# A change to a kernel

A Trainium2 kernel in raw Bass. Each change is traced through the code before it is run; then its result is given, and at the end why.

## The inputs

From the reference program:

~~~python
D_MODEL = 1024
BATCH = 1
SEQ = 256
DEPTH = 2
GRID_W = 64
CTX_LEN = 256
N_MIXERS = 2
N_ATTN_LAYERS = (DEPTH + 1) // 2
N_HGRN_LAYERS = DEPTH // 2
EPS = 1e-6
HEAD_DIM = 64
N_HEADS = D_MODEL // HEAD_DIM
N_KV_HEADS = 4
GROUP = N_HEADS // N_KV_HEADS
WINDOW = 128
BLOCK = 128
ROPE_THETA = 10000.0
ATTN_IN_W = (N_HEADS + 2 * N_KV_HEADS) * HEAD_DIM
HG_EXPAND = 128
HG_HEADS = D_MODEL // HG_EXPAND
HG_DK = HG_EXPAND
HG_DV = D_MODEL // HG_HEADS
HG_DF = HG_HEADS * HG_DK
HG_CHUNK = 32
HG_SPLITS = [HG_DF, 2 * HG_DF, 3 * HG_DF, 3 * HG_DF + D_MODEL]
HG_IN_W = 3 * HG_DF + 2 * D_MODEL
D_FF = 2816
CONV_W = 3
DEPTH_2 = 1
DIL_GROUPS = ((128, 1), (512, 4), (2048, 16))
DIL_HEADS = 4
DIL_WIDTH = len(DIL_GROUPS) * DIL_HEADS * HEAD_DIM
DIL_OUT = DIL_HEADS * HEAD_DIM
SWA_Q_HEADS = 16
SWA_KV_HEADS = 2
SWA_REP = SWA_Q_HEADS // SWA_KV_HEADS
SWA_WINDOW = 128
SWA_Q_WIDTH = SWA_Q_HEADS * HEAD_DIM
SWA_KV_WIDTH = SWA_KV_HEADS * HEAD_DIM
ATTN_BLOCK = 128
TOP_K = 4
def setup_inputs(seed=0):
    out = dict(first_inputs(seed))
    for name, value in second_inputs(seed + 1).items():
        if name != "x":
            out[name + "_2"] = value
    return out
def setup_inputs(seed=0):
    import zlib
    import numpy as np
    out = dict(_drawn_inputs(seed))
    spreads = {}
    factors = {'attn_q_gain': 8.0,
     'attn_k_gain': 6.031,
     'attn_sink': 8.0,
     'ffn_conv_b': 3.255,
     'sinks_2': 4.396,
     'b_gate_2': 8.0,
     'b_up_2': 8.0,
     'b_down_2': 6.51,
     'ln2_b_2': 2.842,
     'hgrn_o_gain': 2.685,
     'hgrn_lb_logits': 2.745,
     'router_b_2': 3.153}
    for name, (base, spread) in spreads.items():
        noise = np.random.default_rng([zlib.crc32(name.encode()), seed]).standard_normal(out[name].shape)
        drawn = base * np.exp(spread * noise) if base else spread * noise
        out[name] = __import__('jax').numpy.asarray(drawn.astype(out[name].dtype))
    for name, factor in factors.items():
        out[name] = (out[name] * factor).astype(out[name].dtype)
    return out
~~~

## The kernel

This version passes the check below. Parts that the changes do not touch are left out, as marked.

~~~python
from contextlib import ExitStack
import numpy as np
import concourse.bass as bass
from concourse import mybir
ALU = mybir.AluOpType
ACT = mybir.ActivationFunctionType
AX = mybir.AxisListType.X
F32 = mybir.dt.float32
F32R = mybir.dt.float32r
I32 = mybir.dt.int32
U8 = mybir.dt.uint8
P = 128
D = 1024
KC = D // P
SEQ, CTX = 256, 256
TOK = SEQ + CTX
NT, XT = TOK // P, SEQ // P
HD = 64
FF = 2816
FC = FF // P
# ... lines 21 to 23 left out
E = 32
SLOTS = 64
UNIT = 4096
RING = 3
PASSES = -(-SEQ // SLOTS)
ITEMS = E * (PASSES - 1)
# ... lines 30 to 53 left out
def constants():
# ... lines 55 to 70 left out
    far = np.float32(1e33)
# ... lines 72 to 78 left out
    put("slot", np.tile(np.arange(SLOTS, dtype=np.float32), (P, 2)))
# ... lines 80 to 89 left out
def program(nc, a, out):
    with ExitStack() as ctx:
        def sb(name, shape, dt=F32):
            return ctx.enter_context(nc.sbuf_tensor(name, shape, dt))
        def sem(name):
            return ctx.enter_context(nc.semaphore(name))
        PS = [ctx.enter_context(nc.psum_tensor(f"bank{i}", [P, 512], F32)) for i in range(BANKS)]
        ring_at = -(-nc.sbuf_base // 32) * 32
        ring = sb("ring", [P, RING, UNIT])
        arena_at = -(-nc.sbuf_base // 32) * 32
        arena = sb("arena", [P, 80 * 256])
        xr_at = -(-nc.sbuf_base // 32) * 32
        xr = sb("xr", [P, NT, D])
        hT_at = -(-nc.sbuf_base // 32) * 32
        hT = sb("hT", [P, KC, TOK])
        gb_at = -(-nc.sbuf_base // 32) * 32
# ... lines 106 to 111 left out
        last_sums = sb("last_sums", [P, 4, TOK])
# ... lines 113 to 124 left out
        last_e = sb("last_e", [P, 4, SEQ])
        def C(name, lo=0, n=None):
            at, w = CONST[name]
            return const[:, at + lo:at + lo + (w if n is None else n)]
        def COL(name, lo=0, n=None):
            at, w = COLS[name]
            return cols[:, at + lo:at + lo + (w if n is None else n)]
        def ROW(name, lo=0, n=None):
# ... lines 133 to 135 left out
        def region(at, *shape):
            n = int(np.prod(shape))
            assert at + n <= 80 * 256, (at, n)
            v = arena[:, at:at + n]
            if len(shape) == 1:
                return v
            names = "abcd"[:len(shape)]
            return v.rearrange(f"p ({' '.join(names)}) -> p {' '.join(names)}",
                               **{k: s for k, s in zip(names, shape)})
# ... lines 145 to 179 left out
        qx_high = high_low("qx_high", [P, KC, TOK], arena_at + 4 * 7168)
        qx_low = high_low("qx_low", [P, KC, TOK], hT_at)
        qw_high = [high_low(f"qw_high{j}", [P, KC, 256], arena_at + 4 * (11264 + 2048 * j)) for j in range(3)]
        Q_BLOCKS = (2, 0, 1)
        Q_HALVES = [(("qkv", b), z) for b in Q_BLOCKS for z in range(2)]
        o_high = high_low("o_high", [P, KC, TOK], arena_at + 4 * 11264)
        o_low = high_low("o_low", [P, KC, TOK], hT_at)
        wo_high = [high_low("wo_high0", [P, KC, 256], arena_at + 4 * 17408),
                   high_low("wo_high1", [P, KC, 256], spare_at),
                   high_low("wo_high2", [P, KC, 256], arena_at + 4 * 7168),
                   high_low("wo_high3", [P, KC, 256], arena_at + 4 * 9216)]
        WO_HALVES = [(("wo0", b), z) for b in range(2) for z in range(2)]
        diag = rope[:, :, :, :, :].rearrange("p w i t c -> p (w i t c)").rearrange("p (t c) -> p t c", t=NT)
        o1_high = high_low("o1_high", [P, KC, SEQ], hT_at)
        o1_low = high_low("o1_low", [P, KC, SEQ], hT_at + 4 * KC * SEQ)
        wo1_high = [high_low(f"wo1_high{j}", [P, KC, 256], at) for j, at in enumerate(
            (arena_at + 4 * 8192, arena_at + 4 * 10240, xr_at + 4 * XT * D, gb_at + 4 * 2 * D))]
        WO1_HALVES = [(("wo1", b), z) for b in range(2) for z in range(2)]
        x2_high = high_low("x2_high", [P, KC, SEQ], hT_at)
        x2_low = high_low("x2_low", [P, KC, SEQ], hT_at + 4 * KC * SEQ)
        w2_first = [high_low("w2_first0", [P, KC, 256], gb_at + 4 * 2 * D),
                    high_low("w2_first1", [P, KC, 256], spare_at)]
        w2_ring = [high_low(f"w2_high{j}", [P, KC, 256], arena_at + 4 * (14336 + 2048 * j)) for j in range(3)]
        SPLIT2 = [("w2", u, z) for u in range(11) for z in range(2)] + [("pa", 0, 0)] + [
            ("pb", b, z) for b in range(2) for z in range(2)]
        PA, PB = 22, 23
        G0 = 14
        pa_high = high_low("pa_high", [P, 2, D], arena_at + 4 * (14336 + 2048 * (PA % 3)))
        wo2_high = [high_low(f"wo2_high{j}", [P, KC, 256], arena_at + 4 * at)
                    for j, at in enumerate((0, 2048, 4096, 12288))]
        keys_low = high_low("keys_low", [P, KC, 256], arena_at + 4 * 11520)
# ... lines 211 to 213 left out
        oB_high = high_low("oB_high", [P, KC, SEQ], xr_at + 4 * XT * D)
        oB_low = high_low("oB_low", [P, KC, SEQ], spare_at)
        m_high = high_low("m_high", [P, KC, SEQ], arena_at + 4 * 9472)
        m_low = high_low("m_low", [P, KC, SEQ], arena_at + 4 * 7424)
        rq = region(0, HG, SEQ)
        rv = region(2048, NT, D)
        rg = region(6144, XT, D)
        rk = region(8192, 4, TOK)
# ... lines 222 to 228 left out
        ro = region(17920, XT, D)
# ... lines 230 to 233 left out
        bK = region(6656, 2, SEQ)
        bv = region(7168, XT, P)
        ga = region(7424, 8, SEQ)
        gb2 = region(9472, 8, SEQ)
        wide_p = nc.alloc_sbuf_tensor_at("wide_p", [P, 2, 6 * SEQ], F32, offset=modp_at)
# ... lines 239 to 248 stand in the diff
        um = region(M0 + 1536, 512)
        sg = region(M0 + 2048, 512)
# ... lines 251 to 257 stand in the diff
        selgT = region(M0 + 6144, 2, XT, P)
        table = region(M0 + 6656, E + 2, 6)
        cur = region(M0 + 6860, 2, 6)
        lgx = region(M0 + 6872, 2, 40)
        top = region(M0 + 6952, 2, 8)
        pick = region(M0 + 6968, 2, 40)
        gate = region(M0 + 7048, 2, E)
        chosen = region(M0 + 7112, 2, E)
        rank = region(M0 + 7176, 3, E)
        extra = region(M0 + 7272, 2, E)
        far = region(M0 + 7336, 3, ITEMS + 2)
        fari = region(M0 + 7630, ITEMS + 2).bitcast(I32)
        npairs = region(M0 + 7728, 1).bitcast(I32)
        tst = region(M0 + 7730, 16)
# ... lines 272 to 278 stand in the diff
        group, reader, nth = {}, [], []
        seen = {"act": 0, "dve": 0}
        def add(key, who):
            assert key not in group, key
            group[key] = len(reader)
# ... lines 284 to 290 left out
        def colblock(w, lo, n):
            return w.rearrange("(k p) n -> p k n", p=P)[:, :, lo:lo + n]
        def ring_col(s, lo, n):
            return ring[:, s, :].rearrange("p (k n) -> p k n", k=KC)[:, :, lo:lo + n]
        def ring_row(s, n):
            return ring[:, s, 0:n * D].rearrange("p (k n) -> p k n", k=n)
        def col_unit(key, w, lo, n=512):
            stream(key, (lambda s: ring_col(s, 0, n), colblock(w, lo, n)))
# ... lines 299 to 316 left out
        def plan_ada2(l, blk):
            if blk not in G_BLOCKS:
                add(("adat", l, blk), "dve")
            for row, v in gate_slots(l, blk):
                add(("adag", l, blk, row), "dve")
        ALL, XS = range(NT), range(XT)
# ... lines 323 to 327 left out
        for t in range(NT):
            for h in range(2):
                add(("turn", "a0", t, h), "dve" if h else "act")
# ... lines 331 to 527 left out
        for key in unit_no:
# ... lines 529 to 532 left out
            elif key[0] == "down":
                last = key[2] == (FC + 3) // 4 - 1
# ... lines 535 to 566 left out
        slot_of, before_load, landed = [], [], []
        cnt, owner, order = [0] * RING, [None] * RING, list(range(RING))
        names = list(unit_no)
        for n, (key, pieces) in enumerate(zip(names, units)):
# ... lines 571 to 578 left out
            before_load.append(owner[s])
            owner[s] = unit_done[n]
            if key[0] == "up":
                owner[RING - 1] = ("psum_ready", group[unit_end[key]] + 1)
            if key == HG_UNITS[-1]:
                owner[RING - 1] = ("psum_ready", group[("ro", 1, 0, 1)] + 1)
            cnt[s] += 16 * len(pieces)
            landed.append((s, cnt[s]))
        unit_landed = [sem(f"unit_landed{i}") for i in range(RING)]
        units_used = sem("units_used")
        psum_ready = sem("psum_ready")
# ... lines 590 to 602 left out
        SEM = {"psum_ready": psum_ready, "units_used": units_used, "w_low": w_low_v}
# ... lines 604 to 627 left out
            sem("gate_logs"), sem("kdec_ready"), sem("diff_ready"), sem("exp_ready"), sem("qk_scaled"))
        last_exp, last_scaled = sem("last_exp"), sem("last_scaled")
        sums_ready, kexp_ready = sem("running_sums_ready"), sem("keys_decay_ready")
        kd_turned, lb_ready, exp_lb = (
            sem("kdec_turned"), sem("lb_ready"), sem("lb_exp"))
        x2_ready, y_ready, route_ready, rank_ready = (
# ... lines 634 to 640 stand in the diff
        gg_ready, gu_ready, hm_ready, sg_ready, hh_ready = (
            sem("gate_closed"), sem("up_closed"), sem("hm_ready"), sem("sg_ready"), sem("hidden_ready"))
        ht_ready, hhT_ready, gd_ready, yg_ready, sums_closed = (
            sem("hiddent_closed"), sem("hhT_ready"), sem("down_closed"), sem("yg_ready"), sem("token_sums_closed"))
        y_runs_ready, gates_ready, gate_closed_t, gateT_ready, bd_landed = (
# ... lines 646 to 652 left out
        def helpers(eng, own, name):
            count, got, last = {}, {}, [-1]
            def do(ins, s=own, n=1):
                count[s.name] = count.get(s.name, 0) + n
                ins.then_inc(s, n)
                eng.wait_ge(s, count[s.name])
# ... lines 659 to 664 left out
            def take(key):
                g = group[key]
                assert reader[g] == name and g > last[0], key
                last[0] = g
                eng.wait_ge(psum_ready, g + 1)
                return PS[g % BANKS]
            def pe_past(key):
# ... lines 672 to 706 stand in the diff
            return eng.value_load(npairs[0:1, 0:1], min_val=0, max_val=ITEMS // 2)
        def further(eng, n, body):
            with eng.If(n > 0):
                with eng.Fori(0, n) as p:
                    body(p)
# ... lines 712 to 724 stand in the diff
                sp.dma_start(out[0, t * P:(t + 1) * P, :], xr[:, t, :]).then_inc(stored, 16)
            sp.wait_ge(stored, 32)
        def low_part(eng, l, fc, g, then):
            s = slot_of[unit_no[("up", l, fc // 2)]]
            raw = ring[:, s, :].rearrange("p (k g i c) -> p k g i c", k=KC, g=2, i=2)[:, :, g, fc % 2, :]
# ... lines 730 to 732 left out
        def _(pool):
            def log_differences(d, b, n):
# ... lines 735 to 738 left out
                pool.tensor_tensor(o, v, v[:, :, :, ref:ref + 1].broadcast_to((P, 4, SEQ // (2 * h), 2 * h)),
                                   ALU.subtract).then_inc(diff_ready, 1)
            pool.wait_ge(psum_ready, group[unit_end[HG_UNITS[-1]]] + 1)
# ... lines 742 to 756 left out
        def _(sp):
            def tokens():
                sp.dma_start(xr[:, 0:XT, :], a["x"][0].rearrange("(t p) d -> p t d", p=P)).then_inc(x_landed, 16)
                sp.dma_start(xr[:, XT:NT, :], a["ctx"][0].rearrange("(t p) d -> p t d", p=P)).then_inc(ctx_landed, 16)
# ... lines 761 to 769 left out
            def gate_biases():
                for g in range(2):
                    sec = a["ada_b"][0][(2 + 3 * g) * D:(3 + 3 * g) * D]
                    for row in (2 * g, 2 * g + 1):
                        sp.dma_start(gb[:, row, :], sec.partition_broadcast(P)).then_inc(rows_landed, 16)
# ... lines 775 to 777 left out
            for n, pieces in enumerate(units):
                for load in early.get(n, ()):
                    load()
                if before_load[n]:
                    sp.wait_ge(SEM[before_load[n][0]], before_load[n][1])
                    if before_load[n][0] == "w_low":
                        sp.wait_ge(w_low, before_load[n][1])
                if n == unit_no[("w2", 4)]:
                    sp.wait_ge(psum_ready, group[("first2", 1, 1)] + 1)
                    for i, name in enumerate(("ln1_g_2", "ln1_b_2", "ln2_g_2", "ln2_b_2")):
                        sp.dma_start(gb[:, i, :], a[name][0].partition_broadcast(P)).then_inc(ln_landed, 16)
                if n == unit_no[("wo2", 1)]:
                    sp.wait_ge(psum_ready, group[("pa", 3)] + 1)
                    sp.dma_start(down_bias, a["b_down_2"][0]).then_inc(bd_landed, 16)
                for dst, src in pieces:
                    sp.dma_start(dst(slot_of[n]), src).then_inc(unit_landed[slot_of[n]], 16)
                if n == unit_no[("ada", 1, 4)]:
                    sp.wait_ge(gates_read, 1)
                    for g, row in ((0, 0), (1, 1)):
                        sec = a["ada_b"][1][(2 + 3 * g) * D:(3 + 3 * g) * D]
                        sp.dma_start(gb[:, row, :], sec.partition_broadcast(P)).then_inc(rows_landed, 16)
            moe_sync(sp)
        @block.tensor
        def _(pe):
# ... lines 802 to 810 left out
            closed = [0]
            def close(ins, key):
                assert group[key] == closed[0], (key, group[key], closed[0])
                closed[0] += 1
                ins.then_inc(psum_ready, 1)
# ... lines 816 to 847 left out
            def turn(tag, tiles, src, ready, chunks=KC):
# ... lines 849 to 858 left out
            def pair(tag, v):
                await_next(xn_ready, 2)
                for q in range(4):
                    key = ("pair", tag, v, q)
                    ps = bank(key)
                    for c in range(2):
                        k = 2 * q + c
                        for t in range(2 * v, 2 * v + 2):
                            m = mm(ps[:, c * SEQ + t % 2 * P:c * SEQ + t % 2 * P + P], xr[:, t, k * P:(k + 1) * P],
                                   diag[:, t, :], True, True)
                    close(m, key)
# ... lines 870 to 877 left out
            def project_split(name, b, t, highs, hi_x, lo_x, low_ready):
                s = unit((name, b))
                for z in range(2):
                    j = 2 * b + z
                    pe.wait_ge(low_ready, j + 1)
                    hi, lo = highs[j], hw_low[:, s, :, 256 * z:256 * z + 256]
                    three_pass((name, b, t), z, [(k, *p) for k in range(KC) for p in ((hi, hi_x), (hi, lo_x), (lo, hi_x))],
                               t, z == 1)
            def ffn(l, T):
# ... lines 887 to 906 left out
                def down(u, t, h):
                    n, s = min(4, FC - 4 * u), slot_of[unit_no["down", l, u]]
                    ps = bank(("down", l, t, h))
                    for i in range(n):
                        k = 4 * u + i
                        tok, col = slice(t * P, (t + 1) * P), slice(h * 512, (h + 1) * 512)
                        if u == 0:
                            m = mm(ps[:, :], hid[l][:, k, tok], ring_row(s, n)[:, i, col], k == 0, False)
                            continue
                        x_hi, w_hi = hid_high[l][:, u % 2, i, tok], down_high[u % 2][:, i, col]
                        mm(ps[:, :], x_hi, w_hi, False, False)
                        mm(ps[:, :], hid_low[l][:, k, tok], w_hi, False, False)
                        m = mm(ps[:, :], x_hi, down_low[:, s, i, col], False, k == FC - 1)
                    if 4 * u + n == FC:
                        close(m, ("down", l, t, h))
                    return m
# ... lines 923 to 928 left out
                last = (FC + 3) // 4 - 1
# ... lines 930 to 956 left out
            def first_turn(t):
                turn("a0", (t,), lambda t: xn4[:, t, :], lambda t: await_next(xn_ready))
# ... lines 959 to 965 left out
            def q_half(j):
                key, z = Q_HALVES[j]
                s = unit(key)
                hi, lo = qw_high[j % 3], hw_low[:, s, :, 256 * z:256 * z + 256]
# ... lines 970 to 1004 left out
            def scores(t, g):
                tok = slice(t * P, (t + 1) * P)
                lo = 0 if t < XT else SEQ
                ps = [bank(("score", t, g, r)) for r in range(4 if t < XT else 2)]
                for r in range(4):
                    half = slice(64 * (r % 2), 64 * (r % 2) + 64)
# ... lines 1011 to 1052 left out
            for j, (key, z) in enumerate(HALVES):
# ... lines 1054 to 1059 left out
                hi, lo = half_buffer(j), hw_low[:, s, :, 256 * z:256 * z + 256]
# ... lines 1061 to 1095 left out
            for d in range(2):
                late = 1 - d
                for b in range(2):
# ... lines 1099 to 1119 left out
                    pe.wait_ge(freed["dve"], nth[group["lev", d, b, NL - 1, 1]])
                    pe.wait_ge(freed["act"], nth[group["lev", d, b, NL, 0]])
# ... lines 1122 to 1147 left out
            def in2_block(j, i, ps, chunks=range(KC)):
                hi, lo = high2(j), hw_low[:, unit(("w2", j // 2)), :, 256 * (j % 2):256 * (j % 2) + 256]
# ... lines 1150 to 1154 left out
            def in2_values(j, ps):
                hi, lo = high2(j), hw_low[:, unit(("w2", j // 2)), :, 256 * (j % 2):256 * (j % 2) + 256]
# ... lines 1157 to 1162 left out
            first = [(j, i, bank(("first2", j, i))) for j in range(2) for i in range(2)]
            for half in range(2):
                if half:
                    turn_x2(*DOWN[1][3])
                pe.wait_ge(x2_low_ready, 2 * half + 2)
# ... lines 1168 to 1198 left out
            def scores2(u):
                kind, t, w = u
# ... lines 1201 to 1204 left out
                for m, e, z in ((2 * pair + z, e, z) for pair, e, z in turns):
                    row, at = banks[m][e]
                    half = slice(64 * z, 64 * z + 64)
# ... lines 1208 to 1214 left out
            def weighted2(i):
                u = U2[i]
                kind, t, w = u
# ... lines 1218 to 1261 left out
            for q in range(4):
# ... lines 1263 to 1265 left out
                hi, lo = high2(PB + q), hw_low[:, s, :, 256 * (q % 2):256 * (q % 2) + 256]
# ... lines 1267 to 1272 left out
            def mixed_out(b, t):
# ... lines 1274 to 1276 left out
                for z in range(2):
                    pe.wait_ge(wo2_low_ready, 2 * b + z + 1)
                    hi, lo = wo2_high[2 * b + z], hw_low[:, s, :, 256 * z:256 * z + 256]
                    parts = [(k, *p) for k in range(KC) for p in ((hi, m_high), (hi, m_low), (lo, m_high))]
# ... lines 1281 to 1286 left out
            def keep_clock(ps, n, at=0):
                for _ in range(n):
                    mm(ps[:, at:at + 384], ident, const[:, 0:384], True, True)
            def turn_y(t):
                if t:
                    keep_clock(bank(("turn", "y2", t, 0)), 3)
                for h in range(2):
                    await_next(y_ready)
                    ps = bank(("turn", "y2", t, h))
                    for i in range(4):
                        m = pe.transpose(ps[:, i * P:(i + 1) * P], xr[:, t, (4 * h + i) * P:(4 * h + i + 1) * P], ident)
                    close(m, ("turn", "y2", t, h))
            def logits(t, ps):
                await_next(hT_ready)
                for k in range(KC):
                    m = mm(ps[:, t * E:(t + 1) * E], hT[:, k, t * P:(t + 1) * P], rw[:, k, :], k == 0, k == KC - 1)
# ... lines 1303 to 1309 left out
            ps = bank(("route",))
            logits(0, ps)
            turn_y(1)
            close(logits(1, ps), ("route",))
# ... lines 1314 to 1322 left out
            BG, BU = PS[0], PS[1]
            BX, BS = PS[2:4], PS[2]
            BH, BD = BG, BU
# ... lines 1326 to 1329 left out
                        m = mm(BX[k // 4][:, k % 4 * P:(k % 4 + 1) * P], y_runs[:, t, k, :], sel[:, t, :],
                               t == 0, t == 1)
                m.then_inc(gx_ready, 1)
            def turn_sel():
                for q in range(2):
# ... lines 1335 to 1369 stand in the diff
                pe.wait_ge(gateT_ready, 1)
                pe.wait_ge(bd_landed, 16)
                for t in XS:
# ... lines 1373 to 1384 stand in the diff
                    combine(1)
# ... lines 1386 to 1402 stand in the diff
            gather()
            pe.wait_ge(gates_ready, 1)
# ... lines 1405 to 1417 stand in the diff
                gather()
# ... lines 1419 to 1437 stand in the diff
            F = freed["act"]
            def ada(l, blk):
                ps = take(("adap", l, blk))
                do(act.activation(modp[:, ada_turn[l, blk], :], ps[:, :], ACT.Copy), F)
                signal(modp_ready)
            def std(n, width, eps="eps6"):
                await_next(ss_ready)
                do(act.activation(stat[:, n:n + width], stat[:, n:n + width], ACT.Sqrt, bias=C(eps)[:, 0:1],
                                  scale=1.0 / {1: D, 4: HD, 64: HD, 8: P}[width]), std_ready)
            def square_sum(t):
                await_next(res_ready)
                do(act.activation(xn[:, 1, :], xr[:, t, :], ACT.Square, accum_out=stat[:, t:t + 1]))
                do(act.activation(stat[:, t:t + 1], stat[:, t:t + 1], ACT.Sqrt, bias=C("eps6")[:, 0:1], scale=1.0 / D),
                   std_ready)
            lows = {}
            def split_pair(tag, v, l, i, high, high_sem, low_sem):
                tok = slice(v * SEQ, (v + 1) * SEQ)
                for q in range(4):
                    n = lows[low_sem.name] = lows.get(low_sem.name, -1) + 1
                    if q % 2 == 0:
                        ps = take(("pair", tag, v, q))
                        if n >= 2:
                            act.wait_ge(low_sem, n - 1)
                        for c in range(2):
                            k, cut = 2 * q + c, slice(c * SEQ, (c + 1) * SEQ)
                            do(act.activation(modp[:, 0, cut], ps[:, cut], ACT.Identity,
                                              bias=modT[:, l, 24 * i + k, v:v + 1], scale=coef[:, l, i, k, v:v + 1]),
# ... lines 1465 to 1485 left out
            def weights_high(l, fc):
                s, count = landed[unit_no[("up", l, fc // 2)]]
# ... lines 1488 to 1494 left out
                raw = ring[:, s, :].rearrange("p (k g i c) -> p k g i c", k=KC, g=2, i=2)
                for g in range(2):
                    do(act.activation(w_split[fc % 2][:, 0, :, g, :], raw[:, :, g, fc % 2, :], ACT.Copy), w_high)
            def ffn(l, T):
# ... lines 1499 to 1516 left out
                for u in range(1, (FC + 3) // 4):
                    m = min(4, FC - 4 * u)
                    if u >= 3:
                        act.wait_ge(units_used, unit_done[unit_no[("down", l, u - 2)]][1])
# ... lines 1521 to 1552 left out
            for t in ALL:
# ... lines 1554 to 1556 left out
                for k in range(4):
                    do(act.activation(hT[:, k, tok], ps[:, k * P:(k + 1) * P], ACT.Identity,
                                      bias=modT[:, 0, k, v:v + 1], scale=coef[:, 0, 0, k, v:v + 1]),
# ... lines 1560 to 1705 left out
            def context_decay(d, b):
                await_next(sums_ready)
                for i in range(4):
                    do(act.activation(kdec(d, b)[:, i, :], kdec(d, b)[:, i, :], ACT.Exp,
                                      bias=b_last(d, b)[:, i:i + 1], scale=-1.0),
# ... lines 1711 to 1719 left out
            def take_level(d, b, n):
# ... lines 1721 to 1725 left out
                for t in XS:
                    ps = take(("lev", d, b, n, t))[:, :].rearrange("p (i c) -> p i c", i=4)
                    act.wait_ge(freed["dve"], nth[group["lev", d, b, -1, t]])
# ... lines 1729 to 1733 left out
            def head_squares(b, t):
                act.wait_ge(freed["dve"], nth[group["ro", 1, b, t]])
# ... lines 1736 to 1950 left out
            def take_item(i):
# ... lines 1952 to 1954 left out
                act.wait_ge(gd_ready, i + 1)
                act.activation(yg[:, :], PS[1][:, :], ACT.Copy).then_inc(yg_ready, 1)
            def pair(p, last=False):
                i = 2 * p
                gate_sigmoid(i)
                act.wait_ge(gt_ready, p + 1)
                take_sel()
                take_item(i)
                gate_sigmoid(i + 1)
                if not last:
                    act.wait_ge(gx_ready, p + 2)
                    take_gather()
                take_item(i + 1)
# ... lines 1968 to 1993 left out
        def _(dve):
# ... lines 1995 to 2582 left out
            do(TT(gate[:, :, :], gate[:, :, :], chosen[:, :, :], ALU.mult))
            do(dve.tensor_reduce(tst[:, 2:4], gate[:, :, :], AX, ALU.add))
            do(dve.reciprocal(tst[:, 2:4], tst[:, 2:4]))
            do(TT(gate[:, :, :], gate[:, :, :], tst[:, 2:4].unsqueeze(2).broadcast_to((P, 2, E)), ALU.mult), gates_ready)
            for j, v in enumerate((chosen, gate)):
# ... lines 2588 to 2599 left out
            def select_tokens():
                for q in range(2):
                    for t in XS:
                        dve.tensor_scalar(sel[:, t, q * SLOTS:(q + 1) * SLOTS], C("slot", 0, SLOTS),
                                          cur[:, q, t:t + 1], cur[:, q, 2 + t:3 + t], ALU.is_equal, ALU.mult)\
                            .then_inc(sel_ready, 1)
            def select_gates():
                for q in range(2):
                    for t in XS:
                        dve.tensor_scalar(selg[:, q, t, :], C("slot"), cur[:, q, t:t + 1], cur[:, q, 4 + t:5 + t],
                                          ALU.is_equal, ALU.mult).then_inc(selg_ready, 1)
            def hidden(i, link):
                dve.wait_ge(gg_ready, i + 1)
# ... lines 2613 to 2615 left out
                dve.wait_ge(gu_ready, i + 1)
# ... lines 2617 to 2620 left out
            def pair(p, last=False):
                i = 2 * p
                link, n = chain(LINK0 + p * LINKS)
                hidden(i, link)
                if not last:
                    dve.wait_ge(gx_ready, p + 1)
                    link(dve.tensor_copy(cur[:, :, :], table[:, bass.ds(i + 2, 2), :]))
                    select_tokens()
                hidden(i + 1, link)
                if not last:
                    dve.wait_ge(gt_ready, p + 1)
                    select_gates()
                assert n[0] == LINKS - last
            link, n = chain(0)
            link(dve.tensor_copy(cur[:, :, :], table[:, 0:2, :]))
            LINK0 = 1
            select_tokens()
            select_gates()
            do(dve.tensor_scalar(extra[:, 0, :], rank[:, 2, :], float(SLOTS), None, ALU.is_gt))
            for k in range(2, PASSES):
# ... lines 2641 to 2652 stand in the diff
            do(TT(far[:, 1, :], far[:, 1, :], far[:, 2, :], ALU.add))
            do(dve.tensor_scalar(fari, far[:, 0, :], float(E - 1), None, ALU.min))
            do(dve.tensor_scalar(far[:, 2, 0:ITEMS // 2], it[:, 0:ITEMS:2], extra[:, 1, E - 1:E], None, ALU.is_lt))
            do(dve.tensor_reduce(far[:, 2, ITEMS:ITEMS + 1], far[:, 2, 0:ITEMS // 2], AX, ALU.add))
            do(dve.tensor_copy(npairs, far[:, 2, ITEMS:ITEMS + 1]), rank_ready)
            with dve.Fori(0, E // 2 - 1) as p:
                pair(p)
            far_pairs = far_count(dve)
            pair(E // 2 - 1, last=True)
            def far_pair(p):
# ... lines 2663 to 2667 left out
                for q in range(2):
                    link(dve.tensor_copy(cur[:, q, :], table[:, bass.ds(far_item(dve, 2 * p + q), 1), :]
                                         .rearrange("p e c -> p (e c)")))
                    link(dve.tensor_scalar(cur[:, q, 0:2], cur[:, q, 0:2], far[:, 1, bass.ds(2 * p + q, 1)], None,
                                           ALU.subtract))
                select_tokens()
# ... lines 2674 to 2683 stand in the diff
                ln_centre(t, 2)
            for t in XS:
                ln_scale(t, 2, out_ready)
def _rows(inputs):
    f = {k: np.asarray(v) for k, v in inputs.items()}
# ... lines 2689 to 2701 left out
BIG = ["x", "ctx", "ada_w", "ada_b", "attn_w_in", "attn_w_out", "hgrn_w_in", "hgrn_w_out", "ffn_w_up", "ffn_w_down",
       "w_in_2", "w_proj_a_2", "w_proj_b_2", "w_out_2", "ln1_g_2", "ln1_b_2", "router_w_2", "w_gate_2", "b_gate_2",
       "w_up_2", "b_up_2", "w_down_2", "b_down_2", "ln2_g_2", "ln2_b_2"]
def kernel(**inputs):
# ... lines 2706 to 2709 left out
    for name, v in _rows(inputs).items():
        v = np.ascontiguousarray(v)
        arrays["in_" + name] = v
        args[name] = nc.dram_tensor("in_" + name, v.shape, mybir.dt.from_np(v.dtype), kind="ExternalInput").ap()
    out = nc.dram_tensor("out", (1, SEQ, D), F32, kind="ExternalOutput").ap()
# ... lines 2715 to 2717 left out
~~~

## The check

Each version is built for the chip and then run in the instruction-level simulator with its race detector on. The run must end, and the outputs must be finite and agree with the reference within bounds. A version can fail by a data race, a semaphore race, a deadlock, NaN or inf, wrong values, a read of memory that it has not written, or a refusal by the build. The simulator fills memory that was never written with NaN and refuses most reads of bytes that still belong to an earlier tile. The race detector takes semaphore waits and drains, with what follows from them, as order. Queue order serves between TensorE's matmuls and transposes, except in the row-tile case below; on another engine it does not order a compute instruction's write after an earlier compute instruction's read, whatever the distance. It also counts as data races, when nothing orders them, two engines on one PSUM bank and 32-partition quadrant, reads included; two matmuls from different row tiles of one tiling mode into one bank and quadrant; and two Pool instructions in which different Q7 cores both read or both write the same 16 partitions, the cores being counted from each operand's start partition. A wait on an engine's compute instruction covers its earlier compute instructions. Most reads of SBUF or PSUM bytes last written under another tensor's name are refused, padding included.

## Change 1, to the kernel above

~~~diff
--- before.py
+++ after.py
@@ -239,10 +239,10 @@
         P2 = [wide_p[:, 0, :], wide_p[:, 1, :], region(11520, 6 * SEQ)]
         PT2 = region(13056, 2, 512)
         junk = last_sums[:, 0:2, :].rearrange("p a b -> p (a b)")
-        moe_slot = [ring[:, i, :] for i in range(RING)] + [region(i * UNIT, UNIT) for i in range(6 - RING)]
-        assert arena_at == ring_at + 4 * RING * UNIT
-        up_w = nc.alloc_sbuf_tensor_at("up_w", [P, 2, UNIT], F32, offset=ring_at + 4 * (RING - 1) * UNIT)
-        moe_slot[2:4] = [up_w[:, j, :] for j in range(2)]
+        freed_w = nc.alloc_sbuf_tensor_at("freed_w", [P, 2, UNIT], F32, offset=xr_at + 4 * XT * D)
+        assert hT_at == xr_at + 4 * NT * D and gb_at == hT_at + 4 * KC * TOK and UNIT * 2 == XT * D + KC * TOK + 2 * D
+        moe_unit = [(ring[:, 1, :], ring[:, 2, :]), (region(0, UNIT), region(UNIT, UNIT)),
+                    (ring[:, 0, :], region(2 * UNIT, UNIT)), (freed_w[:, 0, :], freed_w[:, 1, :])]
         M0 = (6 - RING) * UNIT
         xg = region(M0, KC, 2 * SLOTS)
         hm = region(M0 + 1024, 512)
@@ -251,7 +251,7 @@
         hh = region(M0 + 2560, 512)
         hhT = region(M0 + 3072, 4, P)
         yg = region(M0 + 3584, 512)
-        bias = region(M0 + 4096, D)
+        bias = [region(M0 + 4096, D), last_e[:, :, :].rearrange("p a b -> p (a b)")]
         rw = region(M0 + 5120, KC, E)
         sel = region(M0 + 5376, XT, 2 * SLOTS)
         selg = region(M0 + 5632, 2, XT, P)
@@ -272,7 +272,8 @@
         gateT = region(M0 + 7746, 256)
         down_bias = modp[0:E, :, :].rearrange("p a b -> p (a b)")
         y_runs = xn[:, :, :].rearrange("p t (c q) -> p t c q", c=8)
-        wide = hT[:, :, :].rearrange("p k t -> p (k t)")[:, 0:(ITEMS + 2) * E].rearrange("p (j e) -> p j e", e=E)
+        WIDE = (ITEMS + 2) // 2
+        wide = last_sums[:, :, :].rearrange("p a b -> p (a b)")[:, 0:WIDE * E].rearrange("p (j e) -> p j e", e=E)
         acc = xr[:, XT:NT, :]
         assert xn_at == modp_at + 4 * 1024
         NL = len(LEVELS)
@@ -634,7 +635,8 @@
             sem("x2_ready"), sem("y_ready"), sem("chosen_ready"), sem("table_ready"))
         out_ready, route_max, gate_exp = sem("out_ready"), sem("route_max_ready"), sem("gate_exp_ready")
         ln_landed, rw_landed = sem("ln_landed"), sem("router_landed")
-        gate_landed, up_landed, down_landed = sem("moe_gate_landed"), sem("moe_up_landed"), sem("moe_down_landed")
+        gate_landed, up_landed, down_landed = ([[sem(f"moe_{kind}_landed_{parity}_{half}") for half in ("first", "second")]
+                                                for parity in ("even", "odd")] for kind in ("gate", "up", "down"))
         sel_ready, selg_ready, gx_ready, xg_ready, gt_ready, selgT_ready = (
             sem("sel_ready"), sem("selg_ready"), sem("gather_closed"), sem("xg_ready"), sem("selt_closed"),
             sem("selgT_ready"))
@@ -672,35 +674,55 @@
                 eng.wait_ge(psum_ready, group[key] + 1)
             return do, signal, await_next, take, pe_past
         block = ctx.enter_context(nc.Block())
-        def expert_units(sp, e, i, first=False):
-            def runs(w, e, j):
-                return w[0][bass.ds(e, 1)].rearrange("e (j p c) n -> p (e j) (c n)", j=2, p=P)[:, j, :]
-            def whole(w, e):
-                return w[0][bass.ds(e, 1)].rearrange("e (p c) n -> p (e c n)", p=P)
-            def slot_free(n):
-                if first and n < RING:
-                    sp.wait_ge(SEM[owner[n][0]], owner[n][1])
-                if first and n == RING:
-                    sp.wait_ge(psum_ready, group[("wo2", 1, 1)] + 1)
-            b_src = lambda name: a[name][0][bass.ds(e, 1)]
-            if not first:
-                sp.wait_ge(gg_ready, i)
+        def expert_half(sp, name, e, buffer, j, landed):
+            w = a[name][0][bass.ds(e, 1)]
+            if name == "w_down_2":
+                src = w.rearrange("e (j p c) n -> p (e j) (c n)", j=2, p=P)[:, j, :]
+            else:
+                src = w.rearrange("e (p j c) n -> p (e j) (c n)", j=2, p=P)[:, j, :]
+            sp.dma_start(moe_unit[buffer][j], src).then_inc(landed[j], 16)
+        def expert_weights(sp, name, e, buffer, landed):
             for j in range(2):
-                slot_free(j)
-            sp.dma_start(ring[:, 0:2, :].rearrange("p a b -> p (a b)"), whole(a["w_gate_2"], e)).then_inc(gate_landed, 16)
-            if not first:
-                sp.dma_start(bias[0:1, :], b_src("b_gate_2")).then_inc(gate_landed, 16)
-                sp.wait_ge(gu_ready, i)
-            for j in range(2):
-                slot_free(2 + j)
-                if first and j == 1:
-                    sp.dma_start(bias[0:1, :], b_src("b_gate_2")).then_inc(gate_landed, 16)
-            sp.dma_start(up_w[:, :, :].rearrange("p a b -> p (a b)"), whole(a["w_up_2"], e)).then_inc(up_landed, 16)
-            sp.dma_start(bias[32:33, :], b_src("b_up_2")).then_inc(up_landed, 16)
-            if not first:
-                sp.wait_ge(gd_ready, i)
-            for j in range(2):
-                sp.dma_start(moe_slot[4 + j], runs(a["w_down_2"], e, j)).then_inc(down_landed, 16)
+                expert_half(sp, name, e, buffer, j, landed)
+        def expert_bias(sp, name, e, row, parity, landed):
+            sp.dma_start(bias[parity][row:row + 1, :], a[name][0][bass.ds(e, 1)]).then_inc(landed[parity][1], 16)
+        def first_experts(sp):
+            sp.wait_ge(SEM[owner[1][0]], owner[1][1])
+            expert_half(sp, "w_gate_2", 0, 0, 0, gate_landed[0])
+            expert_bias(sp, "b_gate_2", 0, 0, 0, gate_landed)
+            expert_bias(sp, "b_up_2", 0, 32, 0, up_landed)
+            sp.wait_ge(SEM[owner[2][0]], owner[2][1])
+            expert_half(sp, "w_gate_2", 0, 0, 1, gate_landed[0])
+            sp.wait_ge(psum_ready, group[("wo2", 0, 1)] + 1)
+            expert_half(sp, "w_up_2", 0, 1, 0, up_landed[0])
+            sp.wait_ge(psum_ready, group[("wo2", 1, 1)] + 1)
+            expert_half(sp, "w_up_2", 0, 1, 1, up_landed[0])
+            expert_weights(sp, "w_down_2", 0, 2, down_landed[0])
+            sp.wait_ge(psum_ready, group[("route",)] + 1)
+            expert_weights(sp, "w_gate_2", 1, 3, gate_landed[1])
+            expert_bias(sp, "b_gate_2", 1, 0, 1, gate_landed)
+            expert_bias(sp, "b_up_2", 1, 32, 1, up_landed)
+            sp.wait_ge(gg_ready, 1)
+            expert_weights(sp, "w_up_2", 1, 0, up_landed[1])
+            sp.wait_ge(gu_ready, 1)
+            expert_weights(sp, "w_down_2", 1, 1, down_landed[1])
+        def next_expert(sp, e, turn):
+            n = 3 * turn
+            sp.wait_ge(gd_ready, e - 1)
+            expert_weights(sp, "w_gate_2", e, n % 4, gate_landed[turn % 2])
+            expert_bias(sp, "b_gate_2", e, 0, turn % 2, gate_landed)
+            sp.wait_ge(gg_ready, e)
+            expert_weights(sp, "w_up_2", e, (n + 1) % 4, up_landed[turn % 2])
+            expert_bias(sp, "b_up_2", e, 32, turn % 2, up_landed)
+            sp.wait_ge(gu_ready, e)
+            expert_weights(sp, "w_down_2", e, (n + 2) % 4, down_landed[turn % 2])
+        def far_expert(sp, e, i, q):
+            sp.wait_ge(gd_ready, i)
+            expert_weights(sp, "w_gate_2", e, 0, gate_landed[q])
+            expert_bias(sp, "b_gate_2", e, 0, q, gate_landed)
+            expert_weights(sp, "w_up_2", e, 1, up_landed[q])
+            expert_bias(sp, "b_up_2", e, 32, q, up_landed)
+            expert_weights(sp, "w_down_2", e, 2, down_landed[q])
         def far_item(eng, j):
             return eng.value_load(fari[0:1, bass.ds(j, 1)], min_val=0, max_val=E - 1)
         def far_count(eng):
@@ -712,13 +734,16 @@
         def moe_sync(sp):
             sp.wait_ge(psum_ready, group[("pb", 3)] + 1)
             sp.dma_start(rw[:, :, :], a["router_w_2"][0].rearrange("(k p) n -> p k n", p=P)).then_inc(rw_landed, 16)
-            expert_units(sp, 0, 0, first=True)
-            with sp.Fori(1, E) as e:
-                expert_units(sp, e, e)
+            first_experts(sp)
+            with sp.Fori(0, (E - 4) // 4) as v:
+                for z in range(4):
+                    next_expert(sp, 4 * v + 2 + z, 2 + z)
+            for e in range(E - 2, E):
+                next_expert(sp, e, e)
             sp.wait_ge(rank_ready, 1)
             def far_units(p):
                 for q in range(2):
-                    expert_units(sp, far_item(sp, 2 * p + q), 2 * p + q + E)
+                    far_expert(sp, far_item(sp, 2 * p + q), 2 * p + q + E, q)
             further(sp, far_count(sp), far_units)
             for t in XS:
                 sp.wait_ge(out_ready, 2 * t + 2)
@@ -1335,35 +1360,39 @@
                     for t in XS:
                         m = pe.transpose(BS[:, (2 * q + t) * P:(2 * q + t + 1) * P], selg[:, q, t, :], ident)
                 m.then_inc(gt_ready, 1)
-            def combine(q, last=False):
+            def combine(q, closed=None):
                 for t in XS:
                     for h in range(2):
                         m = mm(SUM[t][h][:, :], selgT[64 * h:64 * h + 64, q, t, :], yg[64 * h:64 * h + 64, :],
-                               False, last)
-                return m
-            def projected(i, q, out, slot, row, landed_sem, done):
-                pe.wait_ge(landed_sem, 32 * (i + 1))
+                               False, closed is not None)
+                    if closed is not None:
+                        m.then_inc(closed, 1)
+            def projected(p, q, out, buffer, row, landed_sem, done):
                 for k in range(KC):
+                    if k % 4 == 0:
+                        pe.wait_ge(landed_sem[q][k // 4], (16, 32)[k // 4] * (p + 1))
                     for f in range(2):
                         mm(out[64 * f:64 * f + 64, :], xg[:, k, q * SLOTS:(q + 1) * SLOTS],
-                           moe_slot[slot + k // 4][:, (k % 4) * D + f * 512:(k % 4) * D + f * 512 + 512],
+                           moe_unit[buffer][k // 4][:, (k % 4) * D + f * 512:(k % 4) * D + f * 512 + 512],
                            k == 0, False)
                 for f in range(2):
                     m = mm(out[64 * f:64 * f + 64, :], C("ones")[row:row + 1, 0:64],
-                           bias[row:row + 1, f * 512:(f + 1) * 512], False, True)
+                           bias[q][row:row + 1, f * 512:(f + 1) * 512], False, True)
                 m.then_inc(done, 1)
             def turn_hidden(i):
                 pe.wait_ge(hh_ready, i + 1)
                 for c in range(4):
                     m = pe.transpose(BH[:, c * P:(c + 1) * P], hh[:, c * P:(c + 1) * P], ident)
                 m.then_inc(ht_ready, 1)
-            def down(i):
-                pe.wait_ge(down_landed, 32 * (i + 1))
+            def down(p, q, buffer):
+                i = 2 * p + q
                 pe.wait_ge(hhT_ready, i + 1)
                 for k in range(KC):
+                    if k % 4 == 0:
+                        pe.wait_ge(down_landed[q][k // 4], 16 * (p + 1))
                     for h in range(2):
                         m = mm(BD[64 * h:64 * h + 64, :], hhT[:, k % 4, 64 * (k // 4):64 * (k // 4) + 64],
-                               moe_slot[4 + k // 4][:, (k % 4) * D + h * 512:(k % 4) * D + h * 512 + 512],
+                               moe_unit[buffer][k // 4][:, (k % 4) * D + h * 512:(k % 4) * D + h * 512 + 512],
                                k == 0, k == KC - 1)
                 m.then_inc(gd_ready, 1)
             def biases():
@@ -1373,12 +1402,12 @@
                     for h in range(2):
                         mm(SUM[t][h][:, :], gateT[0:E, t * P:(t + 1) * P], down_bias[:, h * 512:(h + 1) * 512], True,
                            False)
-            def pair(p, first=False, last=False):
-                i = 2 * p
+            def pair(p, turn, first=False, last=False):
+                i, n = 2 * p, 6 * turn
                 pe.wait_ge(xg_ready, 2 * (p + 1))
-                projected(i, 0, BG, 0, 0, gate_landed, gg_ready)
+                projected(p, 0, BG, n % 4, 0, gate_landed, gg_ready)
                 pe.wait_ge(yg_ready, i + 1)
-                projected(i, 0, BU, 2, 32, up_landed, gu_ready)
+                projected(p, 0, BU, (n + 1) % 4, 32, up_landed, gu_ready)
                 if first:
                     biases()
                 else:
@@ -1386,17 +1415,17 @@
                 pe.wait_ge(selg_ready, 4 * (p + 1))
                 turn_sel()
                 turn_hidden(i)
-                down(i)
-                projected(i + 1, 1, BG, 0, 0, gate_landed, gg_ready)
+                down(p, 0, (n + 2) % 4)
+                projected(p, 1, BG, (n + 3) % 4, 0, gate_landed, gg_ready)
                 pe.wait_ge(yg_ready, i + 2)
-                projected(i + 1, 1, BU, 2, 32, up_landed, gu_ready)
+                projected(p, 1, BU, n % 4, 32, up_landed, gu_ready)
                 pe.wait_ge(selgT_ready, p + 1)
                 if not last:
                     pe.wait_ge(sel_ready, 4 * (p + 2))
                     gather()
                 combine(0)
                 turn_hidden(i + 1)
-                down(i + 1)
+                down(p, 1, (n + 1) % 4)
             keep_clock(SUM[1][1], 2)
             pe.wait_ge(sel_ready, 4)
             pe.wait_ge(y_runs_ready, 2)
@@ -1405,13 +1434,15 @@
             for t in XS:
                 m = pe.transpose(SUM[0][0][0:E, t * P:(t + 1) * P], gate[:, t, :], ident)
             m.then_inc(gate_closed_t, 1)
-            pair(0, first=True)
-            with pe.Fori(1, E // 2 - 1) as p:
-                pair(p)
+            pair(0, 0, first=True)
+            with pe.Fori(0, E // 4 - 1) as v:
+                for z in range(2):
+                    pair(2 * v + 1 + z, 1 + z)
             pe.wait_ge(rank_ready, 1)
             far_pairs = far_count(pe)
-            pair(E // 2 - 1, last=True)
+            pair(E // 2 - 1, E // 2 - 1, last=True)
             pe.wait_ge(yg_ready, E + 1)
+            combine(1, sums_closed)
             def far_pair(p):
                 n = E // 2 + p
                 pe.wait_ge(sel_ready, 4 * (n + 1))
@@ -1419,19 +1450,19 @@
                 pe.wait_ge(xg_ready, 2 * (n + 1))
                 for q in range(2):
                     i = 2 * p + q + E
-                    projected(i, q, BG, 0, 0, gate_landed, gg_ready)
-                    projected(i, q, BU, 2, 32, up_landed, gu_ready)
+                    projected(n, q, BG, 0, 0, gate_landed, gg_ready)
+                    projected(n, q, BU, 1, 32, up_landed, gu_ready)
                     if q:
                         pe.wait_ge(selgT_ready, n + 1)
-                    combine(1 - q)
-                    if not q:
+                        combine(0)
+                    else:
                         pe.wait_ge(selg_ready, 4 * (n + 1))
                         turn_sel()
                     turn_hidden(i)
-                    down(i)
+                    down(n, q, 2)
                     pe.wait_ge(yg_ready, i + 2)
+                combine(1, sums_closed)
             further(pe, far_pairs, far_pair)
-            combine(1, True).then_inc(sums_closed, 1)
         @block.scalar
         def _(act):
             do, signal, await_next, take, pe_past = helpers(act, act_step, "act")
@@ -2641,12 +2672,13 @@
                 do(STT(out=extra[:, 0, :], in0=rank[:, 2, :], scalar=float(k * SLOTS), in1=extra[:, 0, :],
                        op0=ALU.is_gt, op1=ALU.add))
             do(dve.tensor_tensor_scan(extra[:, 1, :], C("ones", 0, E), extra[:, 0, :], 0.0, ALU.mult, ALU.add))
-            bc = lambda v: v.unsqueeze(1).broadcast_to((P, ITEMS + 2, E))
+            bc = lambda v: v.unsqueeze(1).broadcast_to((P, WIDE, E))
             it = C("item")
-            do(TT(wide, bc(extra[:, 1, :]), it.unsqueeze(2).broadcast_to((P, ITEMS + 2, E)), ALU.is_le))
-            do(dve.tensor_reduce(far[:, 0, :], wide, AX, ALU.add))
-            do(TT(wide, wide, bc(extra[:, 0, :]), ALU.mult))
-            do(dve.tensor_reduce(far[:, 1, :], wide, AX, ALU.add))
+            for lo in range(0, ITEMS + 2, WIDE):
+                do(TT(wide, bc(extra[:, 1, :]), it[:, lo:lo + WIDE].unsqueeze(2).broadcast_to((P, WIDE, E)), ALU.is_le))
+                do(dve.tensor_reduce(far[:, 0, lo:lo + WIDE], wide, AX, ALU.add))
+                do(TT(wide, wide, bc(extra[:, 0, :]), ALU.mult))
+                do(dve.tensor_reduce(far[:, 1, lo:lo + WIDE], wide, AX, ALU.add))
             do(TT(far[:, 1, :], it, far[:, 1, :], ALU.subtract))
             do(dve.tensor_scalar(far[:, 1, :], far[:, 1, :], 1.0, float(SLOTS), ALU.add, ALU.mult))
             do(dve.tensor_scalar(far[:, 2, :], far[:, 0, :], float(E - 1), 1e6, ALU.is_gt, ALU.mult))
@@ -2674,10 +2706,11 @@
                 select_gates()
                 for q in range(2):
                     hidden(2 * p + q + E, link)
+                dve.wait_ge(sums_closed, 2 * p + 4)
                 assert n[0] == 8
             further(dve, far_pairs, far_pair)
-            dve.wait_ge(sums_closed, 1)
             for t in XS:
+                dve.wait_ge(sums_closed, t + 1)
                 for h in range(2):
                     mix(t, h, PS[4 + 2 * t + h])
             for t in XS:
~~~

### Trace

1. Hunks in order.
- Views: `freed_w` (8192 words at `xr_at + 4 * XT * D`) and four double-unit buffers `moe_unit` replace `moe_slot`/`up_w`.
- `bias` becomes two buffers, the second on `last_e`.
- `wide` moves from `hT` to `last_sums`, in halves of 49 items.
- Semaphores: gate/up/down landed go from 3 to 12 (kind, parity, half).
- SP: `expert_units` becomes `first_experts`, `next_expert`, `far_expert`; the loop is unrolled by 4.
- PE: `projected`, `down`, `combine`, `pair` take buffers and parity; the loop is unrolled by 2; the far tail has new order, and `sums_closed` counts per `t`.
- DVE: half-width `wide` loop, a wait in `far_pair`, per-`t` waits before `mix`.

2. Layout. `xr` is 4096 words per partition, so its second half is 2048 words; `hT` is 8*512 = 4096; two rows of `gb` are 2048. The sum is 8192 = 2*UNIT, and the printed allocations `xr`, `hT`, `gb` follow one another at sizes that are multiples of 32 bytes, so the assert holds. `ln2` gain and bias sit in `gb` rows 2 and 3, outside `freed_w`. `moe_unit` otherwise uses `ring` 0..2 and arena 0..12288, below M0 = 3*4096 = 12288. No two buffers overlap.

3. Rotation. Number the unit loads u = 3e, 3e+1, 3e+2, with buffer u%4. Expert 0 uses 0,1,2; expert 1 uses 3,0,1; expert 2 uses 2,3,0; expert 3 uses 1,2,3. In `first_experts` the indices are 0,1,2 and 3,0,1. The loop has 7 trips with e = 4v+2+z and turn 2+z, which equals e mod 4; it ends at e = 29, then 30 and 31 follow. On PE, `n = 6 * turn`: pair 1 has 6%4 = 2, pair 2 has 0, pair 15 has 90%4 = 2. Within a pair the order n, n+1, n+2, n+3, n, n+1 matches. PE trips: v = 0..6 give p = 1..14, then 15. All agree with SP.

4. Is a buffer overwritten while read? Load u replaces u-4. Gate 3e replaces expert e-2's down: `sp.wait_ge(gd_ready, e - 1)`. Up replaces expert e-1's gate: `gg_ready` at e. Down replaces expert e-1's up: `gu_ready` at e. Expert 1 uses 1 and 1 likewise. The counts are attached to the closing matmul, and the Trainium skill's TensorE page says matmuls complete in program order. Closed.

5. Could that order deadlock? For expert e, SP asks for expert e-1's gate and up, whose weights were issued a turn earlier. Expert 1's gate needs `route`, which precedes all MoE work on PE. PE at down of expert 0 needs only loads issued before `gg_ready` 1. No cycle.

6. Landing counts. `landed[0]` gets 16 per expert of that parity, `landed[1]` 32 for gate/up (half plus bias), 16 for down. PE waits `(16, 32)[k // 4] * (p + 1)` and `16 * (p + 1)`. Pair 15 wants 256, 512 and 256, and 16 experts per parity supply them. The Trainium skill's DMA page warns that two DMAs in flight on one semaphore can satisfy an intermediate count; here 32 is the full total of the two, and expert e+2's loads wait on expert e's use. The bias is read after the second-half wait. Far pair n = 16+p continues both counts by one per parity.

7. First loads against old contents. Buffer 0 waits owners of ring 1 and 2. Ring 0 no longer has its own owner wait; does anything still read it? `down` of expert 0 follows `("wo2", 1, 1)`, the end of the weight units' last PE reads; low parts there are inputs PE waited for. Arena 0..4096 is loaded after `("wo2", 0, 1)`: `wo2_high` 0 and 1 lie there and serve block 0 only, while `wo2_high[2]` starts at 4096 and `m_low` at 7424. Arena 4096..12288 waits for `("wo2", 1, 1)`. `bias[0]` at 16384..17408 is now written earlier, inside `w2_high1`; `moe_sync` begins with `("pb", 3)`, closing its reader, half 25.

8. `freed_w` is loaded after `("route",)`. Both `logits` calls read `hT` before it, `turn_y` reads only `xr[:, t]` for t = 0, 1, and the ln1 rows were used to make y, on which these transposes wait. `oB_high` was consumed in the `pb` stage. `acc` names the freed half of `xr`; its uses, if any, are in lines left out. Reads by PE are under `freed_w`, the name the DMA writes. `last_e` belongs to the earlier mixer, and PE reads only rows 0 and 32, both written whole.

9. Source patterns. Gate/up use row p*8 + j*4 + c, so half j, chunk c is k = 4j+c, as PE indexes. Is `(e j)` legal when e is not contiguous with j? The old `whole` merged `(e c n)` across the same gap with e of size 1 in code that passed. Closed by that accepted grouping.

10. `wide`: ITEMS = 96, WIDE = 49, 49*32 = 1568 words of 2048. Slices 0:49 and 49:98 cover `it` and `far` exactly. Each step goes through `do`, which waits, so the second trip does not run over the first. `junk` shares these bytes; its printed definition is not followed by a visible late use, and the route chain stands before this point.

11. `sums_closed`. After pair 15, `combine(1, sums_closed)` adds 1 per t, total 2. With no far pairs DVE waits 1 then 2; at 1 it reads `PS[4]`, `PS[5]` while PE may write `PS[6]`, `PS[7]`: different banks. With far pairs, pair p brings the total to 2p+4, exactly DVE's wait, and PE's combine needs no later DVE step.

12. Far data. Is item q=0 combined once, with its own gates? q=0 runs `turn_sel`, ends with `yg_ready` i+2, then q=1 waits `selgT_ready` and runs `combine(0)`; q=1's `yg` is combined by `combine(1, sums_closed)`. The previous second item was combined before the loop or at the prior trip's end. On the chip the stop flag set earlier does not stop later accumulation: the PSUM page says `last_mm` behaves as 0x0. `far_expert` waits `gd_ready` i before buffers 0,1,2 and `bias[q]`; PE uses 0,1,2.

13. Forecast: no fault met. The riskiest new access is the gate load of expert 1 into `freed_w` across `xr`, `hT` and `gb`, closed by the wait on `("route",)`; the residual doubt is unseen uses of `acc`, `junk` and `last_e`. The version should pass.

Verdict before the run: it passes the check (chance of passing: 80 in 100).

### Result

The version passed the check.

## Why change 1 passed

A near version failed with a semaphore race:

~~~text
SemaphoreRace: PE (I-10154) waits for semaphore $201 moe_gate_landed_first >= 16, which can be met by SP (I-448) (incremented it to 16) and also by SP (I-460) (incremented it to 32): on hardware the wait may pass after either.
~~~

From that version to this one (the hunks that bear on the fault; 6 others are left out):

~~~diff
--- before.py
+++ after.py
@@ -636,7 +636,6 @@
         out_ready, route_max, gate_exp = sem("out_ready"), sem("route_max_ready"), sem("gate_exp_ready")
         ln_landed, rw_landed = sem("ln_landed"), sem("router_landed")
-        gate_landed = [sem("moe_gate_landed_first"), sem("moe_gate_landed_second")]
-        up_landed = [sem("moe_up_landed_first"), sem("moe_up_landed_second")]
-        down_landed = [sem("moe_down_landed_first"), sem("moe_down_landed_second")]
+        gate_landed, up_landed, down_landed = ([[sem(f"moe_{kind}_landed_{parity}_{half}") for half in ("first", "second")]
+                                                for parity in ("even", "odd")] for kind in ("gate", "up", "down"))
         sel_ready, selg_ready, gx_ready, xg_ready, gt_ready, selgT_ready = (
             sem("sel_ready"), sem("selg_ready"), sem("gather_closed"), sem("xg_ready"), sem("selt_closed"),
@@ -682,47 +681,47 @@
             else:
                 src = w.rearrange("e (p j c) n -> p (e j) (c n)", j=2, p=P)[:, j, :]
-            sp.dma_start(moe_unit[buffer][j], src).then_inc(landed_sem[j], 16)
-        def expert_weights(sp, name, e, buffer, landed_sem):
+            sp.dma_start(moe_unit[buffer][j], src).then_inc(landed[j], 16)
+        def expert_weights(sp, name, e, buffer, landed):
             for j in range(2):
-                expert_half(sp, name, e, buffer, j, landed_sem)
-        def expert_bias(sp, name, e, row, parity, landed_sem):
-            sp.dma_start(bias[parity][row:row + 1, :], a[name][0][bass.ds(e, 1)]).then_inc(landed_sem[1], 16)
+                expert_half(sp, name, e, buffer, j, landed)
+        def expert_bias(sp, name, e, row, parity, landed):
+            sp.dma_start(bias[parity][row:row + 1, :], a[name][0][bass.ds(e, 1)]).then_inc(landed[parity][1], 16)
         def first_experts(sp):
             sp.wait_ge(SEM[owner[1][0]], owner[1][1])
-            expert_half(sp, "w_gate_2", 0, 0, 0, gate_landed)
+            expert_half(sp, "w_gate_2", 0, 0, 0, gate_landed[0])
             expert_bias(sp, "b_gate_2", 0, 0, 0, gate_landed)
             expert_bias(sp, "b_up_2", 0, 32, 0, up_landed)
             sp.wait_ge(SEM[owner[2][0]], owner[2][1])
-            expert_half(sp, "w_gate_2", 0, 0, 1, gate_landed)
+            expert_half(sp, "w_gate_2", 0, 0, 1, gate_landed[0])
             sp.wait_ge(psum_ready, group[("wo2", 0, 1)] + 1)
-            expert_half(sp, "w_up_2", 0, 1, 0, up_landed)
+            expert_half(sp, "w_up_2", 0, 1, 0, up_landed[0])
             sp.wait_ge(psum_ready, group[("wo2", 1, 1)] + 1)
-            expert_half(sp, "w_up_2", 0, 1, 1, up_landed)
-            expert_weights(sp, "w_down_2", 0, 2, down_landed)
+            expert_half(sp, "w_up_2", 0, 1, 1, up_landed[0])
+            expert_weights(sp, "w_down_2", 0, 2, down_landed[0])
             sp.wait_ge(psum_ready, group[("route",)] + 1)
-            expert_weights(sp, "w_gate_2", 1, 3, gate_landed)
+            expert_weights(sp, "w_gate_2", 1, 3, gate_landed[1])
             expert_bias(sp, "b_gate_2", 1, 0, 1, gate_landed)
             expert_bias(sp, "b_up_2", 1, 32, 1, up_landed)
             sp.wait_ge(gg_ready, 1)
-            expert_weights(sp, "w_up_2", 1, 0, up_landed)
+            expert_weights(sp, "w_up_2", 1, 0, up_landed[1])
             sp.wait_ge(gu_ready, 1)
-            expert_weights(sp, "w_down_2", 1, 1, down_landed)
+            expert_weights(sp, "w_down_2", 1, 1, down_landed[1])
         def next_expert(sp, e, turn):
             n = 3 * turn
             sp.wait_ge(gd_ready, e - 1)
-            expert_weights(sp, "w_gate_2", e, n % 4, gate_landed)
+            expert_weights(sp, "w_gate_2", e, n % 4, gate_landed[turn % 2])
             expert_bias(sp, "b_gate_2", e, 0, turn % 2, gate_landed)
             sp.wait_ge(gg_ready, e)
-            expert_weights(sp, "w_up_2", e, (n + 1) % 4, up_landed)
+            expert_weights(sp, "w_up_2", e, (n + 1) % 4, up_landed[turn % 2])
             expert_bias(sp, "b_up_2", e, 32, turn % 2, up_landed)
             sp.wait_ge(gu_ready, e)
-            expert_weights(sp, "w_down_2", e, (n + 2) % 4, down_landed)
+            expert_weights(sp, "w_down_2", e, (n + 2) % 4, down_landed[turn % 2])
         def far_expert(sp, e, i, q):
             sp.wait_ge(gd_ready, i)
-            expert_weights(sp, "w_gate_2", e, 0, gate_landed)
+            expert_weights(sp, "w_gate_2", e, 0, gate_landed[q])
             expert_bias(sp, "b_gate_2", e, 0, q, gate_landed)
-            expert_weights(sp, "w_up_2", e, 1, up_landed)
+            expert_weights(sp, "w_up_2", e, 1, up_landed[q])
             expert_bias(sp, "b_up_2", e, 32, q, up_landed)
-            expert_weights(sp, "w_down_2", e, 2, down_landed)
+            expert_weights(sp, "w_down_2", e, 2, down_landed[q])
         def far_item(eng, j):
             return eng.value_load(fari[0:1, bass.ds(j, 1)], min_val=0, max_val=E - 1)
@@ -1369,8 +1368,8 @@
                     if closed is not None:
                         m.then_inc(closed, 1)
-            def projected(i, q, out, buffer, row, landed_sem, done):
+            def projected(p, q, out, buffer, row, landed_sem, done):
                 for k in range(KC):
                     if k % 4 == 0:
-                        pe.wait_ge(landed_sem[k // 4], (16, 32)[k // 4] * (i + 1))
+                        pe.wait_ge(landed_sem[q][k // 4], (16, 32)[k // 4] * (p + 1))
                     for f in range(2):
                         mm(out[64 * f:64 * f + 64, :], xg[:, k, q * SLOTS:(q + 1) * SLOTS],
@@ -1406,7 +1406,7 @@
                 i, n = 2 * p, 6 * turn
                 pe.wait_ge(xg_ready, 2 * (p + 1))
-                projected(i, 0, BG, n % 4, 0, gate_landed, gg_ready)
+                projected(p, 0, BG, n % 4, 0, gate_landed, gg_ready)
                 pe.wait_ge(yg_ready, i + 1)
-                projected(i, 0, BU, (n + 1) % 4, 32, up_landed, gu_ready)
+                projected(p, 0, BU, (n + 1) % 4, 32, up_landed, gu_ready)
                 if first:
                     biases()
~~~

The easiest place to break is the run-ahead of the weight loads. With four buffers, `first_experts` loads expert 1's gate (`"w_gate_2", 1, 3`) after `("route",)`, without waiting for expert 0's gate to be used.

In the near version both first halves incremented `moe_gate_landed_first`, and PE waited for 16. The message says SP's I-448 took it to 16 and I-460 took it to 32. The message names no experts, but these are the first halves of experts 0 and 1: they are the first two increments that the code issues on that semaphore, and twelve instructions lie from one to the other in `first_experts`, as from I-448 to I-460. The rule is the message's: a wait that either increment can meet is refused. The Trainium skill's DMA page gives the chip's reason: loads in flight on one semaphore can fill each other's count.

Here `gate_landed[0]` and `gate_landed[1]` part the two experts, and PE waits `(16, 32)[k // 4] * (p + 1)`. Expert 2 is the next to touch the even set, after `sp.wait_ge(gd_ready, e - 1)`, that is 1. The matmul that signals it follows PE's gate waits for expert 0.

Up and down need the same split: expert 1's weights (its up bias is issued still earlier) follow `gg_ready` 1 and `gu_ready` 1, both reached before PE's waits for expert 0's. Expert 2's follow `gg_ready` 2 and `gu_ready` 2, after those waits. A shared up or down semaphore alone was not run.

The trace in hindsight. The forecast was right. Step 6 decided it: separate counts per parity, and "expert e+2's loads wait on expert e's use". It never stated the run-ahead of expert 1 that makes parity necessary.

Step 3 is false in "turn 2+z, which equals e mod 4": the turns are 2, 3, 4, 5, while e mod 4 is 2, 3, 0, 1. They agree only modulo 4, which is enough for `n % 4` and `turn % 2`.

Step 7 (the low parts read from ring 0) and step 8 (the late use of `oB_high` and `last_e`) rested partly on left-out lines, as did step 10 on `junk`. The pass settles the doubts about `acc`, `junk` and `last_e` for the simulated run only.

To carry over. When deeper buffering lets the next load be issued before the previous one's landing wait is passed, check for each semaphore that the increments beyond a count are issued only after a signal that follows the wait on that count, or are otherwise ordered after that wait or after the increments that it counts.
